# A change to a kernel

A Trainium2 kernel in Tile for eight cores. Each change is traced through the code before it is run; then its result is given, and at the end why.

## The inputs

From the reference program:

~~~python
D_MODEL = 1024
BATCH = 1
SEQ = 512
DEPTH = 1
CTX_LEN = 256
GRID_W = 64
GLA_HEADS = 4
GLA_KEY = D_MODEL // 2
GLA_VAL = D_MODEL
GLA_DK = GLA_KEY // GLA_HEADS
GLA_DV = GLA_VAL // GLA_HEADS
GLA_RANK = 16
GLA_CHUNK = 64
GLA_GATE_NORM = 16.0
CONV_D = D_MODEL
CONV_K = 31
SGU_D = D_MODEL
SGU_GROUPS = 8
SGU_GC = SGU_D // SGU_GROUPS
SGU_CHUNK = 128
N_BRANCH = 3
D_FF = ((8 * D_MODEL + 3 * 256 - 1) // (3 * 256)) * 256
IN_SPLITS = (GLA_KEY, GLA_KEY, GLA_VAL, 2 * GLA_RANK, GLA_VAL, 2 * CONV_D, 2 * SGU_D, N_BRANCH * D_MODEL)
IN_COLS = sum(IN_SPLITS)
EPS = 1e-6
kernel_name = 'hybrid_gla_conv_sgu_dit_block'
_first_inputs = setup_float32
_narrow_inputs = setup_float32
~~~

The reference program's inputs, by name, type and shape, before any split over the cores:

~~~text
x: bfloat16 [1, 512, 1024]
c: bfloat16 [1, 1024]
ctx: bfloat16 [1, 256, 1024]
c_ctx: bfloat16 [1024]
w_ada: bfloat16 [1, 1024, 6144]
b_ada: bfloat16 [1, 6144]
norm1_g: bfloat16 [1, 1024]
norm2_g: bfloat16 [1, 1024]
w_in: bfloat16 [1, 1024, 10272]
gla_a_up: bfloat16 [1, 2, 16, 512]
gla_a_b: bfloat16 [1, 2, 512]
gla_norm_g: bfloat16 [1, 1024]
w_o_gla: bfloat16 [1, 1024, 1024]
conv_w: bfloat16 [1, 31, 1024]
conv_b: bfloat16 [1, 1024]
conv_ln_g: bfloat16 [1, 1024]
conv_ln_b: bfloat16 [1, 1024]
w_o_conv: bfloat16 [1, 1024, 1024]
sgu_ln_g: bfloat16 [1, 1024]
sgu_ln_b: bfloat16 [1, 1024]
sgu_ws: bfloat16 [1, 8, 128, 128]
sgu_b: bfloat16 [1, 8, 128]
w_o_sgu: bfloat16 [1, 1024, 1024]
w_out: bfloat16 [1, 1024, 1024]
w_ffn_in: bfloat16 [1, 1024, 5632]
w_ffn_out: bfloat16 [1, 2816, 1024]
final_g: bfloat16 [1024]
~~~

## The kernel

This version passes the check below.

~~~python
import numpy as np
import ml_dtypes
from concourse import mybir
import concourse.bass as bass
BF = mybir.dt.bfloat16
F32 = mybir.dt.float32
A = mybir.AluOpType
ACT = mybir.ActivationFunctionType
AX = mybir.AxisListType
EPS = 1e-6
C8 = ("core_a", "core_b", "hbm")
C4 = ("core_a", "core_b")
D = 1024
T = 512
TC = 256
FM = (128, 128, 96)
def input_shard_spec():
    return {
        "conv_w": (None, None, C8),
        "conv_b": (None, C8),
        "sgu_ln_g": (None, C8),
        "sgu_ln_b": (None, C8),
        "gla_norm_g": (None, C8),
        "sgu_b": (None, C8, None),
        "sgu_ws": (None, C8, None, None),
        "gla_a_b": (None, None, C4),
        "gla_a_up": (None, None, None, C4),
    }
def _consts():
    i = np.arange(128)
    dirs = np.stack([i % 32 < 16, i % 32 > 15], axis=1)
    ident = np.eye(128)
    same = (i[:, None] // 64) == (i[None, :] // 64)
    mf = same & (i[:, None] <= i[None, :])
    mb = same & (i[:, None] > i[None, :])
    i32 = np.tile(np.eye(32), (4, 1))
    return np.concatenate([ident, dirs, mf, mb, i32, 0.5 * i32], axis=1).astype(ml_dtypes.bfloat16)
def kernel(tc, ins, outs):
    nc = tc.nc
    from contextlib import ExitStack
    with ExitStack() as es:
        sb = es.enter_context(tc.sbuf_pool(name="sb", bufs=1))
        wk = es.enter_context(tc.sbuf_pool(name="wk", bufs=2))
        w2 = es.enter_context(tc.sbuf_pool(name="w2", bufs=7))
        pp = es.enter_context(tc.psum_pool(name="pp", bufs=8))
        _body(tc, nc, ins, outs, sb, wk, w2, pp, es)
from contextlib import ExitStack
def _body(tc, nc, ins, outs, sb, wk, w2, pp, es):
    V, S, P = nc.vector, nc.scalar, nc.tensor
    out = outs[0]
    ins = {k: v[:] for k, v in ins.items()}
    def psum(shape, dt=F32):
        return pp.tile(shape, dt, tag="b", name="ps")
    x6 = es.enter_context(tc.sbuf_pool(name="x6", bufs=3))
    xp = [x6.tile([128, 2, D], BF, name="x6t") for t in range(3)]
    sp_order = [nc.sync.dma_start(out=xp[0][:], in_=ins["x"][0][0:256].rearrange("(t p) d -> p t d", p=128))]
    pid = nc.sync.partition_id()
    GA1 = sb.tile([128, 8, 4], F32, name="GA1")
    GA2 = sb.tile([128, 8, 4], F32, name="GA2")
    gS = sb.tile([128, 8, 8], F32, name="gS")
    cR = sb.tile([128, 8, 64], BF, name="cR")
    bR = sb.tile([128, 8, 64], BF, name="bR")
    oR = sb.tile([128, 8, 64], BF, name="oR")
    rR = sb.tile([128, 8, 64], BF, name="rR")
    GG = sb.tile([128, 8, 3, 64], BF, name="GG")
    gR = [GG[:].rearrange("p r b f -> p (r b) f")[:, 8 * i : 8 * i + 8, :] for i in range(3)]
    hR = [sb.tile([FM[j], 8, 64], BF, name="hR%d" % j) for j in range(3)]
    f4 = es.enter_context(tc.sbuf_pool(name="f4", bufs=4))
    e2 = es.enter_context(tc.sbuf_pool(name="e2", bufs=11))
    e1 = es.enter_context(tc.sbuf_pool(name="e1", bufs=8))
    w16 = es.enter_context(tc.sbuf_pool(name="w16", bufs=4))
    es1 = es.enter_context(ExitStack())
    state = {}
    def open_cc(stack, bufs):
        state["cc"] = stack.enter_context(
            tc.collective(replica_groups=[list(range(8))], shared_outs=[t if isinstance(t, bass.AP) else t[:] for t in bufs], sems=len(bufs))
        )
        state["sems"] = list(state["cc"].sems)
    open_cc(es1, [GA1, GA2, gS, cR, bR, oR, rR] + [GG[:, :, b, :] for b in range(3)])
    def a2a(dst, src):
        cc = state["cc"]
        s = state["sems"].pop(0)
        inc = cc.remote_dma_broadcast_einops(
            dst[:], src[:].rearrange("p (s f) -> p s f", s=8), remote_sem=s, rearrange="R p S f -> S p R f"
        )
        cc.wait_inc(s, inc, acquire=[dst[:]])
        return G.add(cc.last_trigger)
    def bcast(dst, src, pat):
        cc = state["cc"]
        s = state["sems"].pop(0)
        inc = cc.remote_dma_broadcast_einops(dst, src, remote_sem=s, repeat=pat)
        cc.wait_inc(s, inc, acquire=[dst])
        return G.add(cc.last_trigger)
    PH = {}
    class Chain:
        last = None
        def __getattr__(self, nm):
            f = getattr(nc.gpsimd, nm)
            def g(*a, **k):
                return self.add(f(*a, **k))
            return g
        def add(self, i):
            if self.last is not None:
                nosync(i.ins, self.last.ins)
            self.last = i
            return i
    G = Chain()
    def nosync(a, b):
        tc.add_manual_dep(
            a, b.name, mybir.DependencyInfo(mybir.DependencyClass.NoSync, mybir.DependencyReason.DATA), reason="act table"
        )
    def phase(n, name, after):
        p = S.preload_act_table_set(name)
        PH[n] = (p, [])
        for m in after:
            for i in PH[m][1]:
                nosync(p.ins, i.ins)
            nosync(p.ins, PH[m][0].ins)
    def act(n, *a, **k):
        i = S.activation(*a, **k)
        nosync(i.ins, PH[n][0].ins)
        PH[n][1].append(i)
        return i
    def spdma(**k):
        d = nc.sync.dma_start(**k)
        if sp_order:
            nosync(d.ins, sp_order[-1].ins)
        sp_order.append(d)
        return d
    w_in = ins["w_in"][0]
    w_ada = ins["w_ada"][0]
    def wslice(src, off, n, name):
        t = w2.tile([128, 8, n], BF, name="w2k") if n <= 128 else (x6 if n == 352 else sb).tile([128, 8, n], BF, name="x6t" if n == 352 else name)
        spdma(out=t[:], in_=src[:, bass.ds(off, n)].rearrange("(k p) c -> p k c", p=128))
        return t
    phase(0, "exp_and_others", [])
    cst = nc.inline_tensor(_consts(), name="cst")
    idt = sb.tile([128, 130], BF, name="idt")
    CR = sb.tile([16, 128], BF, name="CR")
    nc.scalar.dma_start(out=CR[0:8, :], in_=ins["c"].rearrange("o (k p) -> (o k) p", p=128))
    nc.scalar.dma_start(out=CR[8:16, :], in_=ins["c_ctx"].rearrange("(k p) -> k p", p=128))
    nc.scalar.dma_start(out=idt[:], in_=cst[:, 0:130])
    NCST = 256 + 64
    CST = sb.tile([128, NCST], BF, name="CST")
    ident = idt[:, 0:128]
    maskf = CST[:, 0:128]
    maskb = CST[:, 128:256]
    scant = sb.tile([128, T], BF, name="scant")
    V.memset(scant[:], 1.0)
    V.memset(scant[:, ::64], 0.0)
    scanm = scant[:]
    i32 = CST[:, 256:288]
    i32h = CST[:, 288:320]
    E1 = sb.tile([58, 128], BF, name="E1")
    xb = [xp[t // 2][:, t % 2, :] for t in range(6)]
    def xload(i, src):
        return spdma(out=xp[i][:], in_=src.rearrange("(t p) d -> p t d", p=128))
    nc.scalar.dma_start(out=xp[1][:], in_=ins["x"][0][256:512].rearrange("(t p) d -> p t d", p=128))
    nc.scalar.dma_start(out=E1[0:8, :], in_=ins["norm1_g"].rearrange("o (k p) -> (o k) p", p=128))
    nc.scalar.dma_start(out=E1[8:56, :], in_=ins["b_ada"][0].rearrange("(k p) -> k p", p=128))
    nc.scalar.dma_start(out=E1[56:58, :], in_=ins["gla_a_b"][0])
    wA1 = f4.tile([128, 8, 256], BF, name="f4t")
    spdma(out=wA1[:], in_=w_ada[:, bass.ds(pid * 256, 256)].rearrange("(k p) c -> p k c", p=128))
    aup = sb.tile([128, 2, 128], BF, name="aup")
    aupc = sb.tile([128, 128], BF, name="aupc")
    for j in range(4):
        nc.gpsimd.dma_start(out=aupc[32 * j : 32 * j + 32, :], in_=ins["gla_a_up"][0].rearrange("d q c -> (d q) c"))
    NR = 31 + 3 + 16
    VR = sb.tile([NR, 128], BF, name="VR")
    r0 = 0
    rows = {}
    def vrow(name, src, n):
        nonlocal r0
        rows[name] = r0
        G.dma_start(out=VR[r0 : r0 + n, :], in_=src)
        r0 += n
    q_off = (pid // 2) * 128
    wa = sb.tile([128, 8, 32], BF, name="wa")
    spdma(out=wa[:], in_=w_in[:, 2048:2080].rearrange("(k p) c -> p k c", p=128))
    wq = wslice(w_in, q_off, 128, "wq")
    wa_dma = sp_order[-1]
    xload(2, ins["ctx"][0])
    spdma(out=CST[:], in_=cst[:, 130:])
    wkk = wslice(w_in, q_off + 512, 128, "wkk")
    wv = wslice(w_in, pid * 128 + 1024, 128, "wv")
    wc2 = wslice(w_in, pid * 128 + 4128, 128, "wc2")
    wc1 = wslice(w_in, pid * 128 + 3104, 128, "wc1")
    wr = wslice(w_in, pid * 128 + 2080, 128, "wr")
    wsv = wslice(w_in, pid * 128 + 6176, 128, "wsv")
    wsr = sb.tile([128, 128], BF, name="wsr")
    spdma(out=wsr[:], in_=ins["sgu_ws"][0, 0])
    srow = sb.tile([1, 256], BF, name="srow")
    spdma(out=srow[:, 0:128], in_=ins["sgu_ln_b"])
    spdma(out=srow[:, 128:256], in_=ins["sgu_b"][0])
    wsu = wslice(w_in, pid * 128 + 5152, 128, "wsu")
    wgt = wslice(w_in, pid * 384 + 7200, 384, "wgt")
    wg = [wgt[:, :, b * 128 : b * 128 + 128] for b in range(3)]
    hTt = [sb.tile([128, 2, T], BF, name="hTt%d" % i) for i in range(4)]
    hct = [e2.tile([128, 4, TC], BF, name="e2t") for i in range(2)]
    def hT(k, sl=slice(0, T)):
        return hTt[k // 2][:, k % 2, sl]
    def hc(k, sl=slice(0, TC)):
        return hct[k // 4][:, k % 4, sl]
    win = []
    NWIN = [2]
    def paced(**k):
        d = spdma(**k)
        win.append(d)
        if len(win) > NWIN[0]:
            tc.add_manual_dep(
                d.ins,
                win[-1 - NWIN[0]].ins.name,
                mybir.DependencyInfo(mybir.DependencyClass.Sync, mybir.DependencyReason.DATA),
                reason="room for the exchanges between the loads",
            )
        return d
    def big(src):
        t = w16.tile([128, 8, D], BF, name="w16t")
        v = src.rearrange("(k p) c -> p k c", p=128)
        for i in range(4):
            paced(out=t[:, 2 * i : 2 * i + 2, :], in_=v[:, 2 * i : 2 * i + 2, :])
        return t
    xown = sb.tile([128, T], BF, name="xown")
    fgb = sb.tile([128, T], BF, name="fgb")
    for i in range(2):
        spdma(out=xown[64 * i : 64 * i + 64, :], in_=ins["x"][0][bass.ds(pid * 64, 64), i * T : i * T + T])
        spdma(out=fgb[64 * i : 64 * i + 64, :], in_=ins["final_g"][i * T : i * T + T].unsqueeze(0).to_broadcast([64, T]))
    fold = sb.tile([128, 128], F32, name="fold")
    wo = [big(ins["w_o_sgu"][0])]
    wA2 = w2.tile([128, 4, 256], BF, name="w2k"), w2.tile([128, 4, 256], BF, name="w2k")
    wA2b = w2.tile([128, 4, 256], BF, name="w2k"), w2.tile([128, 4, 256], BF, name="w2k")
    wA2 = (wA2, wA2b)
    for j in range(2):
        for i in range(2):
            spdma(
                out=wA2[j][i][:],
                in_=w_ada[i * 512 : i * 512 + 512, bass.ds(pid * 512 + 2048 + j * 256, 256)].rearrange(
                    "(k p) c -> p k c", p=128
                ),
            )
    wo += [big(ins["w_o_conv"][0])]
    wo += [big(ins["w_o_gla"][0])]
    wout = big(ins["w_out"][0])
    NWIN[0] = 3
    wfg = x6.tile([128, 8, 352], BF, name="x6t")
    wfu = x6.tile([128, 8, 352], BF, name="x6t")
    for w_, off in ((wfg, 0), (wfu, 2816)):
        for i in range(2):
            paced(
                out=w_[:, 4 * i : 4 * i + 4, :],
                in_=ins["w_ffn_in"][0][512 * i : 512 * i + 512, bass.ds(pid * 352 + off, 352)].rearrange(
                    "(k p) c -> p k c", p=128
                ),
            )
    v2w = sb.tile([128, T], BF, name="v2w")
    V.memset(v2w[:], 0.0)
    ones_b = sb.tile([128, 128], BF, name="ones_b")
    V.memset(ones_b[:], 1.0)
    ones_c = sb.tile([128, 1], BF, name="ones_c")
    V.memset(ones_c[:], 1.0)
    moments = sb.tile([128, 2], BF, name="moments")
    V.memset(moments[:, 0:1], -1.0 / D)
    V.memset(moments[:, 1:2], 1.0 / D)
    mhalf = sb.tile([128, 4], F32, name="mhalf")
    V.memset(mhalf[:], -0.5)
    epst = sb.tile([128, 1], F32, name="epst")
    V.memset(epst[:], EPS)
    def rsqrt(dst, src, mul=1.0 / D):
        G.tensor_scalar(dst, src, mul, EPS, A.mult, A.add)
        return G.tensor_tensor(dst, dst, mhalf[0 : dst.shape[0], 0 : dst.shape[1]], A.pow)
    def spread(vals, n):
        dg = wk.tile([64, n, 64], BF, name="dg")
        V.tensor_tensor(
            dg[:], ident[0:64, 0:64].unsqueeze(1).to_broadcast([64, n, 64]), vals.unsqueeze(2).to_broadcast([64, n, 64]), A.mult
        )
        ps = psum([128, n, 64])
        state["spread"] = P.matmul(
            ps[:].rearrange("p a b -> p (a b)"), ones_b[0:64, :], dg[:].rearrange("p a b -> p (a b)"), start=True, stop=True
        )
        return ps
    ones_r = sb.tile([1, 128], BF, name="ones_r")
    V.memset(ones_r[:], 1.0)
    hcp = sb.tile([128, 8, 94], BF, name="hcp")
    V.memset(hcp[:], 0.0)
    a_sb = sb.tile([128, T + TC], BF, name="a_sb")
    v2 = e2.tile([128, 4, 2, 128], BF, name="e2t")
    V.memset(v2[:], 0.0)
    wps = psum([128, T])
    for i in range(9):
        P.matmul(wps[:], ones_b[:], v2w[:], start=True, stop=True)
    ce = sb.tile([16, 128], F32, name="ce")
    act(0, ce[:], CR[:], ACT.Tanh, scale=0.5)
    CS = sb.tile([16, 128], BF, name="CS")
    V.scalar_tensor_tensor(CS[:], ce[:], 1.0, CR[:], A.add, A.mult)
    ps = psum([128, 16], BF)
    P.transpose(ps[:], CS[:], ident[0:16, 0:16])
    CT = sb.tile([128, 2, 8], BF, name="CT")
    ctc = V.tensor_scalar_mul(CT[:].rearrange("p a b -> p (a b)"), ps[:], 0.5)
    pa = psum([128, 2, 2])
    for i in range(2):
        for k in range(8):
            pal = P.matmul(pa[:, i, :], wA1[:, k, i * 128 : i * 128 + 128], CT[:, :, k], start=(k == 0), stop=(k == 7))
    sA1 = sb.tile([128, 4], F32, name="sA1")
    sA1c = V.tensor_copy(sA1[:], pa[:].rearrange("p a b -> p (a b)"))
    bcast(GA1[:], sA1[:], "R p f -> S p R f")
    tc.add_manual_dep(
        wa_dma.ins,
        sA1c.ins.name,
        mybir.DependencyInfo(mybir.DependencyClass.Sync, mybir.DependencyReason.DATA),
        reason="loads behind the first exchange",
    )
    def vt(nm, n=1, o=0):
        return VT[:, rows[nm] + o : rows[nm] + o + n]
    VT = sb.tile([128, NR], F32, name="VT")
    for i in range(11):
        i_ = P.matmul(wps[:], ones_b[:], v2w[:], start=True, stop=True)
        if i == 0:
            nosync(i_.ins, pal.ins)
    ss = sb.tile([128, 6], F32, name="ss")
    rs = sb.tile([128, 6], F32, name="rs")
    a1 = sb.tile([128, 8, 2], F32, name="a1")
    sh1 = sb.tile([128, 8, 2], F32, name="sh1")
    ET = sb.tile([128, 58], F32, name="ET")
    def mod1():
        ps = psum([128, 58], BF)
        P.transpose(ps[:], E1[:], ident[0:58, 0:58])
        etc_ = V.tensor_copy(ET[:], ps[:])
        nosync(etc_.ins, state["scl0"].ins)
        return etc_
    def mod2():
        gav = GA1[:].rearrange("p r (i x) -> p (r i) x", i=2)
        i_ = V.tensor_tensor(sh1[:], gav[:, 0:8, :], ET[:, 8:16].unsqueeze(2).to_broadcast([128, 8, 2]), A.add)
        nosync(i_.ins, state["scl1"].ins)
        V.scalar_tensor_tensor(
            a1[:], gav[:, 8:16, :], 1.0, ET[:, 16:24].unsqueeze(2).to_broadcast([128, 8, 2]), A.add, A.add
        )
        a1i = V.tensor_tensor(a1[:], a1[:], ET[:, 0:8].unsqueeze(2).to_broadcast([128, 8, 2]), A.mult)
        return a1i
    def normal(i):
        for t in (2 * i, 2 * i + 1):
            junk = hTt[t % 4][:].rearrange("p a b -> p (a b)")
            if t % 2 == 0:
                sqa = S.activation(junk, xb[t], ACT.Square, accum_out=ss[:, t : t + 1])
            else:
                sq = V.scalar_tensor_tensor(junk, xb[t], 1.0, xb[t], A.mult, A.mult, accum_out=ss[:, t : t + 1])
                nosync(sq.ins, (ctc if i == 0 else sA1c).ins)
        rsqrt(rs[:, 2 * i : 2 * i + 2], ss[:, 2 * i : 2 * i + 2])
        for t in (2 * i, 2 * i + 1):
            scl = V.tensor_scalar(xb[t], xb[t], rs[:, t : t + 1], None, A.mult)
            if t == 2:
                nosync(scl.ins, mod1().ins)
        state["scl%d" % i] = scl
        return sqa, scl
    normal(0)
    sqa, scl = normal(1)
    a1i = mod2()
    vrow("conv_w", ins["conv_w"][0], 31)
    for nm in ("conv_b", "sgu_ln_g", "gla_norm_g"):
        vrow(nm, ins[nm], 1)
    cnb = f4.tile([128, 2, D], BF, name="f4t")
    DGc = cnb[:, 0, :].rearrange("p (a b) -> p a b", b=128)
    gbr = cnb[0:2, 1, :]
    G.dma_start(out=gbr[0:1, :], in_=ins["conv_ln_g"])
    G.dma_start(out=gbr[1:2, :], in_=ins["conv_ln_b"])
    for nm in ("norm2_g", "conv_ln_g"):
        vrow(nm, ins[nm].rearrange("o (k p) -> (o k) p", p=128), 8)
    pT = [psum([128, 2, T], BF) for kk in range(3)]
    pT3 = [psum([128, T], BF) for j in range(2)]
    def pt_(k):
        return pT[k // 2][:, k % 2, :] if k < 6 else pT3[k - 6][:]
    for th_ in range(2):
        for k in range(8):
            for t in (2 * th_, 2 * th_ + 1):
                P.transpose(pt_(k)[:, t * 128 : t * 128 + 128], xb[t][:, k * 128 : k * 128 + 128], ident)
    for k in range(8):
        if k in (0, 1, 6):
            hact = S.activation(hT(k), pt_(k), ACT.Identity, bias=sh1[:, k, 0:1], scale=a1[:, k, 0:1])
        else:
            hlast = V.tensor_scalar(hT(k), pt_(k), a1[:, k, 0:1], sh1[:, k, 0:1], A.mult, A.add)
    def proj(w, m=128, src=None, n=T, at=8, hook=None, after=None):
        src = hT if src is None else src
        ps = psum([m, n])
        last = after
        for k in range(8):
            if k == at:
                last = hook()
            i_ = P.matmul(ps[:], w[:, k, 0:m], src(k), start=(k == 0), stop=(k == 7))
            if last is not None:
                nosync(i_.ins, last.ins)
                last = None
        state["pe"] = i_
        return ps
    phase(1, "softplus_and_others", [0])
    nosync(PH[1][0].ins, sqa.ins)
    LG = f4.tile([128, 2, T], F32, name="f4t")
    nab = sb.tile([128, 2], F32, name="nab")
    i_ = V.tensor_scalar_mul(nab[:], ET[:, 56:58], -1.0)
    nosync(i_.ins, a1i.ins)
    G.tensor_tensor(
        aup[:], aupc[:].unsqueeze(1).to_broadcast([128, 2, 128]), idt[:, 128:130].unsqueeze(2).to_broadcast([128, 2, 128]), A.mult
    )
    def proj_a(src, n):
        ps = psum([128, n])
        for k in range(8):
            c_ = 32 * (k % 4)
            i_ = P.matmul(
                ps[c_ : c_ + 32, :], wa[:, k, :], src(k), start=(k < 4), stop=(k > 3), tile_position=(0, c_),
                skip_group_check=True,
            )
            if k == 0:
                nosync(i_.ins, state["pe"].ins)
        state["pe"] = i_
        return ps
    pq = proj(wq)
    pa_ = proj_a(hT, T)
    asc = V.tensor_copy(a_sb[:, 0:T], pa_[:])
    def decay():
        for d in range(2):
            z = psum([128, T])
            i_ = P.matmul(z[:], aup[:, d, :], a_sb[:, 0:T], start=True, stop=True)
            act(1, LG[:, d, :], z[:], ACT.Softplus, scale=-1.0, bias=nab[:, d : d + 1])
        return i_
    pk = proj(wkk, at=4, hook=decay, after=state["pe"])
    junk = hct[0][:].rearrange("p a b -> p (a b)")
    i_ = S.activation(junk, xb[4], ACT.Square, accum_out=ss[:, 4:5])
    nosync(i_.ins, hact.ins)
    junk = hct[1][:].rearrange("p a b -> p (a b)")
    i_ = V.scalar_tensor_tensor(junk, xb[5], 1.0, xb[5], A.mult, A.mult, accum_out=ss[:, 5:6])
    nosync(i_.ins, hlast.ins)
    nosync(asc.ins, i_.ins)
    rsqrt(rs[:, 4:6], ss[:, 4:6])
    for t in (4, 5):
        i_ = V.tensor_scalar(xb[t], xb[t], rs[:, t : t + 1], None, A.mult)
        nosync(i_.ins, hlast.ins)
    for kk in range(2):
        ps = psum([128, 4, TC], BF)
        for j in range(4):
            for t in range(2):
                k = kk * 4 + j
                P.transpose(ps[:, j, t * 128 : t * 128 + 128], xb[4 + t][:, k * 128 : k * 128 + 128], ident)
        for j in range(4):
            k = kk * 4 + j
            if kk == 0:
                S.activation(hc(k), ps[:, j, :], ACT.Identity, bias=sh1[:, k, 1:2], scale=a1[:, k, 1:2])
            else:
                V.tensor_scalar(hc(k), ps[:, j, :], a1[:, k, 1:2], sh1[:, k, 1:2], A.mult, A.add)
    pv = psum([128, 4, 128])
    for t in range(4):
        for k in range(8):
            pvl = P.matmul(pv[:, t, :], hT(k, slice(t * 128, t * 128 + 128)), wv[:, k, :], start=(k == 0), stop=(k == 7))
    vt_ = e1.tile([128, 4, 128], BF, name="e1t")
    S.copy(vt_[:], pv[:])
    G.tensor_copy(v2[0:64, :, 0, :], vt_[0:64, :, :])
    G.tensor_copy(v2[64:128, :, 1, :], vt_[64:128, :, :])
    CL = e2.tile([128, 2, TC], F32, name="e2t")
    state["pe"] = pvl
    pca = proj_a(hc, TC)
    V.tensor_copy(a_sb[:, T : T + TC], pca[:])
    def decay_ctx():
        z = psum([128, 2, TC])
        for d in range(2):
            i_ = P.matmul(z[:, d, :], aup[:, d, :], a_sb[:, T : T + TC], start=True, stop=True)
        for d in range(2):
            act(1, CL[:, d, :], z[:, d, :], ACT.Softplus, scale=-1.0, bias=nab[:, d : d + 1])
        return i_
    pc2 = proj(wc2, at=3, hook=decay_ctx, after=state["pe"])
    phase(2, "exp_and_others", [1])
    ps = psum([128, NR], BF)
    P.transpose(ps[:], VR[:], ident[0:NR, 0:NR])
    V.tensor_copy(VT[:], ps[:])
    DG = sb.tile([128, 31, 32], BF, name="DG")
    G.tensor_tensor(
        DG[:],
        i32h.unsqueeze(1).to_broadcast([128, 31, 32]),
        vt("conv_w", 31).unsqueeze(2).to_broadcast([128, 31, 32]),
        A.mult,
    )
    th = wk.tile([128, T], BF, name="th")
    act(2, th[:], pc2[:], ACT.Tanh, scale=0.5)
    pc1 = proj(wc1)
    V.scalar_tensor_tensor(
        hcp[:, :, 15:79],
        th[:].rearrange("p (r w) -> p r w", w=64),
        1.0,
        pc1[:].rearrange("p (r w) -> p r w", w=64),
        A.add,
        A.mult,
    )
    BC = f4.tile([128, 2, T], F32, name="f4t")
    V.tensor_tensor_scan(BC[:, 0, :], scanm, LG[:, 0, :], 0.0, A.mult, A.add)
    V.tensor_tensor_scan(BC[:, 1, ::-1], scanm, LG[:, 1, ::-1], 0.0, A.mult, A.add)
    EB = f4.tile([128, 2, T], F32, name="f4t")
    EN = LG
    QE = e2.tile([128, 2, T], BF, name="e2t")
    KE = e2.tile([128, 2, T], BF, name="e2t")
    for d in range(2):
        act(2, EN[:, d, :], BC[:, d, :], ACT.Exp, scale=1.0 / 16)
        V.tensor_tensor(KE[:, d, :], pk[:], EN[:, d, :], A.mult)
    for d in range(2):
        act(2, EB[:, d, :], BC[:, d, :], ACT.Exp, scale=-1.0 / 16)
        V.scalar_tensor_tensor(QE[:, d, :], pq[:], 128.0**-0.5, EB[:, d, :], A.mult, A.mult)
    KD = e2.tile([128, 2, T], BF, name="e2t")
    for d in range(2):
        G.tensor_tensor(
            KD[:, d, :].rearrange("p (n c) -> p n c", c=64),
            KE[:, d, :].rearrange("p (n c) -> p n c", c=64),
            EB[:, d, :].rearrange("p (n c) -> p n c", c=64)[:, :, 63 if d == 0 else 0].unsqueeze(2).to_broadcast([128, 8, 64]),
            A.mult,
        )
    G.tensor_tensor(
        DGc,
        ident.unsqueeze(1).to_broadcast([128, 8, 128]),
        vt("conv_ln_g", 8).unsqueeze(2).to_broadcast([128, 8, 128]),
        A.mult,
    )
    for i in range(2):
        G.tensor_tensor(fold[:, 64 * i : 64 * i + 64], ident[:, 0:64], ident[:, 64:128], A.add)
    CB = e2.tile([128, 2, TC], F32, name="e2t")
    onest = sb.tile([128, TC], BF, name="onest")
    V.memset(onest[:], 1.0)
    for d in range(2):
        V.tensor_tensor_scan(CB[:, d, :], onest[:], CL[:, d, :], 0.0, A.mult, A.add)
    V.tensor_tensor(CB[:, 1, :], CB[:, 1, :], CL[:, 1, :], A.subtract)
    cbt = sb.tile([128, 1], F32, name="cbt")
    V.tensor_scalar_mul(cbt[:], CB[:, 0, TC - 1 : TC], -1.0 / 16)
    CW = CL
    act(2, CW[:, 0, :], CB[:, 0, :], ACT.Exp, scale=1.0 / 16, bias=cbt[:])
    act(2, CW[:, 1, :], CB[:, 1, :], ACT.Exp, scale=-1.0 / 16)
    pck = proj(wkk, 128, hc, TC)
    KC = e1.tile([128, 2, TC], BF, name="e1t")
    for d in range(2):
        V.tensor_tensor(KC[:, d, :], pck[:], CW[:, d, :], A.mult)
    pcv = psum([128, 2, 128])
    for t in range(2):
        for k in range(8):
            P.matmul(pcv[:, t, :], hc(k, slice(t * 128, t * 128 + 128)), wv[:, k, :], start=(k == 0), stop=(k == 7))
    vc = sb.tile([128, 2, 128], BF, name="vc")
    S.copy(vc[:], pcv[:])
    phase(3, "gelu_apprx_tanh_and_others", [2])
    psv = psum([128, 4, 128])
    for t in range(4):
        for k in range(8):
            P.matmul(psv[:, t, :], hT(k, slice(t * 128, t * 128 + 128)), wsv[:, k, :], start=(k == 0), stop=(k == 7))
    stS = sb.tile([128, 8], F32, name="stS")
    sv = e1.tile([128, 4, 128], BF, name="e1t")
    jk = sb.tile([128, 128], BF, name="jk")
    for t in range(4):
        act(3, sv[:, t, :], psv[:, t, :], ACT.Gelu_apprx_tanh, accum_out=stS[:, t : t + 1])
        V.scalar_tensor_tensor(jk[:], sv[:, t, :], 1.0, sv[:, t, :], A.mult, A.mult, accum_out=stS[:, 4 + t : 5 + t])
    bcast(gS[:], stS[:], "R p f -> S p R f")
    hg = sb.tile([128, 1], F32, name="hg")
    V.tensor_scalar_mul(hg[:], vt("gla_norm_g"), 0.5)
    pr = proj(wr)
    thr = wk.tile([128, T], BF, name="th")
    act(3, thr[:], pr[:], ACT.Tanh, scale=0.5)
    prg = sb.tile([128, T], BF, name="prg")
    V.tensor_scalar(prg[:], pr[:], hg[:], None, A.mult)
    sr = sb.tile([128, T], BF, name="sr")
    V.scalar_tensor_tensor(sr[:], thr[:], 1.0, prg[:], A.add, A.mult)
    a2a(rR, sr)
    ps = psum([128, 4, 128], BF)
    for d in range(2):
        for t in range(2):
            P.transpose(ps[:, d * 2 + t, :], KC[:, d, t * 128 : t * 128 + 128], ident)
    KCT = e1.tile([128, 4, 128], BF, name="e1t")
    V.tensor_copy(KCT[:], ps[:])
    ps = psum([128, 128], BF)
    P.transpose(ps[:], wsr[:], ident)
    wsT = sb.tile([128, 128], BF, name="wsT")
    V.tensor_copy(wsT[:], ps[:])
    ps = psum([128, 8, 128], BF)
    for d in range(2):
        for t in range(4):
            P.transpose(ps[:, d * 4 + t, :], KD[:, d, t * 128 : t * 128 + 128], ident)
    KT = e2.tile([128, 8, 128], BF, name="e2t")
    V.tensor_copy(KT[:], ps[:])
    pS0 = psum([128, 2, 128])
    for d in range(2):
        for t in range(2):
            P.matmul(pS0[:, d, :], KCT[:, d * 2 + t, :], vc[:, t, :], start=(t == 0), stop=(t == 1))
    SBt = [e2.tile([128, 8, 128], BF, name="e2t") for d in range(2)]
    for d in range(2):
        S.copy(SBt[d][:, 0 if d == 0 else 7, :], pS0[:, d, :])
    pcg = [psum([128, T]) for g in range(4)]
    for i in range(31):
        j = i % 4
        for g in range(4):
            rows_ = slice(32 * g, 32 * g + 32)
            P.matmul(
                pcg[g][32 * j : 32 * j + 32, :].rearrange("p (r w) -> p r w", w=64),
                DG[rows_, i, :],
                hcp[rows_, :, i : i + 64],
                start=(i < 4),
                stop=(i > 26),
                tile_position=(32 * g, 32 * j),
                skip_group_check=True,
            )
    cvs = x6.tile([128, 4, T], BF, name="x6t")
    for g in range(4):
        cvl = S.copy(cvs[:, g, :], pcg[g][:])
    ps = psum([1, 128])
    P.matmul(ps[:], ones_c[:], wsT[:], start=True, stop=True)
    rsum = sb.tile([1, 128], BF, name="rsum")
    V.tensor_copy(rsum[:], ps[:])
    AM = []
    for d in range(2):
        pA = psum([128, 4, 128])
        for t in range(4):
            sl = slice(t * 128, t * 128 + 128)
            P.matmul(pA[:, t, :], KE[:, d, sl], QE[:, d, sl], start=True, stop=True)
        am = e1.tile([128, 4, 128], BF, name="e1t")
        m = maskf if d == 0 else maskb
        V.tensor_tensor(am[:], pA[:], m.unsqueeze(1).to_broadcast([128, 4, 128]), A.mult)
        AM.append(am)
    ps = psum([128, 128])
    P.matmul(ps[:], srow[:, 0:128], rsum[:], start=True, stop=False)
    P.matmul(ps[:], ones_r[:], srow[:, 128:256], start=False, stop=True)
    TB = sb.tile([128, 128], F32, name="TB")
    V.tensor_copy(TB[:], ps[:])
    for i in (2,):
        pg = proj(wg[i])
        t = sb.tile([128, T], BF, name="gt%d" % i)
        gi = act(3, t[:], pg[:], ACT.Tanh, scale=0.5)
        if i == 2:
            nosync(gi.ins, cvl.ins)
        a2a(GG[:, :, i, :], t)
    pcv_ = psum([128, T])
    for g in range(4):
        i_ = P.matmul(
            pcv_[32 * g : 32 * g + 32, :], i32, cvs[:, g, :], start=True, stop=True, tile_position=(0, 32 * g),
            skip_group_check=True,
        )
        nosync(i_.ins, state["pe"].ins)
        state["pe"] = i_
    yc = sb.tile([128, T], BF, name="yc")
    S.activation(yc[:], pcv_[:], ACT.Identity, bias=vt("conv_b"))
    a2a(bR, yc)
    for half in range(2):
        for d in range(2):
            tp = half if d == 0 else 1 - half
            pU = psum([128, 2, 2, 128])
            for t2 in range(2):
                t = tp * 2 + t2
                i_ = P.matmul(
                    pU[:, t2, :, :], KT[:, d * 4 + t, :], v2[:, t, :, :], start=True, stop=True
                )
                nosync(i_.ins, state["pe"].ins)
            order = range(4) if d == 0 else range(3, -1, -1)
            for j in order:
                n = tp * 4 + j
                last = 7 if d == 0 else 0
                if n == last:
                    continue
                col = n * 64 + (63 if d == 0 else 0)
                V.scalar_tensor_tensor(
                    SBt[d][:, n + 1 if d == 0 else n - 1, :], SBt[d][:, n, :], EB[:, d, col : col + 1],
                    pU[:, j // 2, j % 2, :], A.mult, A.add,
                )
    sst = sb.tile([128, 8], F32, name="sst")
    V.tensor_reduce(sst[:], gS[:].rearrange("p r n -> p n r"), AX.X, A.add)
    V.tensor_scalar_mul(sst[:], sst[:], 1.0 / D)
    svar = sb.tile([128, 4], F32, name="svar")
    V.tensor_tensor(svar[:], sst[:, 0:4], sst[:, 0:4], A.mult)
    V.tensor_tensor(svar[:], sst[:, 4:8], svar[:], A.subtract)
    rsqrt(svar[:], svar[:], 1.0)
    psu = proj(wsu)
    su = sb.tile([128, T], BF, name="su")
    act(3, su[:], psu[:], ACT.Gelu_apprx_tanh)
    pa2 = psum([128, 4])
    for n in range(4):
        for k in range(8):
            P.matmul(
                pa2[:, n : n + 1],
                wA2[n // 2][k // 4][:, k % 4, (n % 2) * 128 : (n % 2) * 128 + 128],
                CT[:, 0, k : k + 1],
                start=(k == 0),
                stop=(k == 7),
            )
    ad2 = sb.tile([128, 4], F32, name="ad2")
    V.tensor_copy(ad2[:], pa2[:])
    bcast(GA2[:], ad2[:], "R p f -> S p R f")
    for i in (1,):
        pg = proj(wg[i])
        t = sb.tile([128, T], BF, name="gt%d" % i)
        gi = act(3, t[:], pg[:], ACT.Tanh, scale=0.5)
        if i == 2:
            nosync(gi.ins, cvl.ins)
        a2a(GG[:, :, i, :], t)
    bsq = wk.tile([128, 8, 64], BF, name="bsq")
    bs_ = V.tensor_tensor(bsq[:], bR[:], bR[:], A.mult)
    svn = e1.tile([128, 4, 128], BF, name="e1t")
    for t in range(4):
        V.tensor_scalar(svn[:, t, :], sv[:, t, :], sst[:, t : t + 1], svar[:, t : t + 1], A.subtract, A.mult)
    psp = psum([128, 4, 128])
    for t in range(4):
        P.matmul(psp[:, t, :], svn[:, t, :], wsT[:], start=True, stop=True)
    sp = e1.tile([128, 4, 128], BF, name="e1t")
    i_ = V.scalar_tensor_tensor(
        sp[:], psp[:], vt("sgu_ln_g"), TB[:].unsqueeze(1).to_broadcast([128, 4, 128]), A.mult, A.add
    )
    nosync(i_.ins, bs_.ins)
    oC = sb.tile([128, T], BF, name="oC")
    V.tensor_tensor(oC[:], sp[:].rearrange("p a b -> p (a b)"), su[:], A.mult)
    a2a(cR, oC)
    pst = psum([64, 3])
    for k in range(8):
        P.matmul(pst[:, 0:2], bR[:, k, :], moments[:], start=(k == 0), stop=(k == 7))
    for k in range(8):
        P.matmul(pst[:, 2:3], bsq[:, k, :], moments[:, 1:2], start=(k == 0), stop=(k == 7))
    cs = sb.tile([64, 3], F32, name="cs")
    V.tensor_copy(cs[:], pst[:])
    cvar = sb.tile([64, 1], F32, name="cvar")
    V.scalar_tensor_tensor(cvar[:], cs[:, 0:1], cs[:, 1:2], cs[:, 2:3], A.mult, A.add)
    rsqrt(cvar[:], cvar[:], 1.0)
    mrs = sb.tile([64, 2], BF, name="mrs")
    V.memset(mrs[:, 1:2], 1.0)
    V.tensor_tensor(mrs[:, 0:1], cs[:, 0:1], cvar[:], A.mult)
    po = psum([128, T])
    for t in range(4):
        for d in range(2):
            P.matmul(
                po[:, t * 128 : t * 128 + 128], vt_[:, t, :], AM[d][:, t, :], start=(t == 0 and d == 0), stop=False,
                skip_group_check=True,
            )
    for i in range(8):
        for d in range(2):
            n = i if d == 0 else 7 - i
            P.matmul(
                po[:, n * 64 : n * 64 + 64], SBt[d][:, n, :], QE[:, d, n * 64 : n * 64 + 64], start=False,
                stop=(i == 7 and d == 1), skip_group_check=True,
            )
    oraw = sb.tile([128, T], BF, name="oraw")
    S.copy(oraw[:], po[:])
    a2a(oR, oraw)
    for i in (0,):
        pg = psum([128, T])
        for k in range(8):
            if k == 4:
                pc = spread(cvar[:], 1)
                prow = psum([2, 64])
                P.matmul(prow[:], mrs[:], ident[0:64, 0:64], start=True, stop=True)
            P.matmul(pg[:], wg[i][:, k, :], hT(k), start=(k == 0), stop=(k == 7))
        t = sb.tile([128, T], BF, name="gt%d" % i)
        gi = act(3, t[:], pg[:], ACT.Tanh, scale=0.5)
        if i == 2:
            nosync(gi.ins, cvl.ins)
        a2a(GG[:, :, i, :], t)
    phase(4, "silu_and_others", [3])
    row = sb.tile([2, 64], BF, name="row")
    V.tensor_copy(row[:], prow[:])
    yn = e1.tile([128, 8, 64], BF, name="e1t")
    V.tensor_tensor(yn[:], bR[:], pc[:, 0:1, :].to_broadcast([128, 8, 64]), A.mult)
    osq = wk.tile([128, 8, 64], BF, name="bsq")
    V.tensor_tensor(osq[:], oR[:], oR[:], A.mult)
    og = e1.tile([128, 8, 64], BF, name="e1t")
    og_ = V.tensor_tensor(og[:], oR[:], rR[:], A.mult)
    sec = sb.tile([128, 32], F32, name="sec")
    V.tensor_tensor(sec[:], GA2[:].rearrange("p r f -> p (r f)"), ET[:, 24:56], A.add)
    a2 = sb.tile([128, 8], F32, name="a2")
    V.scalar_tensor_tensor(a2[:], sec[:, 16:24], 1.0, vt("norm2_g", 8), A.add, A.mult)
    V.tensor_scalar_mul(sec[:, 0:8], sec[:, 0:8], 0.5)
    wfo = []
    wfo_v = ins["w_ffn_out"][0].rearrange("(r f) c -> f r c", f=352)
    def load_wfo(j, after=None, t=None, pieces=range(4), m=2):
        if t is None:
            t = w16.tile([128, 8, D], BF, name="w16t")
            wfo.append(t)
        for i in pieces:
            d = paced(
                out=t[0 : FM[j], m * i : m * i + m, :], in_=wfo_v[128 * j : 128 * j + FM[j], m * i : m * i + m, :]
            )
            if after is not None and i == pieces[0]:
                tc.add_manual_dep(
                    d.ins,
                    after.ins.name,
                    mybir.DependencyInfo(mybir.DependencyClass.Sync, mybir.DependencyReason.DATA),
                    reason="loads behind the exchange",
                )
    load_wfo(0, pieces=range(2), m=1)
    def branch(w, src, between={}):
        py = psum([128, 8, 64])
        last = None
        for m in range(8):
            if m in between:
                last = between[m]()
            for k in range(8):
                i_ = P.matmul(py[:, m, :], w[:, k, m * 128 : m * 128 + 128], src[:, k, :], start=(k == 0), stop=(k == 7))
                if last is not None:
                    nosync(i_.ins, last.ins)
                    last = None
        return py
    oB = e1.tile([128, 8, 64], BF, name="e1t")
    ors = sb.tile([64, 4], F32, name="ors")
    def conv_norm():
        pn = psum([128, 8, 64])
        for k in range(8):
            P.matmul(
                pn[:, k, :], gbr[:, k * 128 : k * 128 + 128], row[:], start=(k == 0), stop=False, skip_group_check=True
            )
        for k in range(8):
            last = P.matmul(pn[:, k, :], DGc[:, k, :], yn[:, k, :], start=False, stop=(k == 7), skip_group_check=True)
        act(4, oB[:], pn[:], ACT.Silu)
        return last
    def gla_norm():
        pst = psum([64, 4])
        for n in range(4):
            for k in range(2):
                P.matmul(pst[:, n : n + 1], osq[:, 2 * n + k, :], ones_c[:], start=(k == 0), stop=(k == 1))
        state["ors"] = V.tensor_scalar(ors[:], pst[:], 1.0 / 256, EPS, A.mult, A.add)
        G.tensor_tensor(ors[:], ors[:], mhalf[0:64, :], A.pow)
    def norms():
        gla_norm()
        return conv_norm()
    py = branch(wo[0], cR, {5: norms})
    yacc = e2.tile([128, 8, 64], F32, name="e2t")
    i_ = V.scalar_tensor_tensor(yacc[:], gR[2][:], 1.0, py[:], A.add, A.mult)
    nosync(i_.ins, state["ors"].ins)
    es1.close()
    gh01 = [f4.tile([128, 2, 8, 128], BF, name="f4t") for i in range(2)]
    gh = [gh01[p // 2][:, p % 2, :, :] for p in range(4)]
    RW = sb.tile([1, 8, 64], BF, name="RW")
    go = [f4.tile([128, 8, 256], BF, name="f4t") for i in range(2)]
    open_cc(es, gh + [RW] + hR + go)
    gb = []
    dgs = []
    for n, o in (("g1b", 0), ("g2b", 24)):
        dg = e2.tile([128, 8, 128], BF, name="e2t")
        G.tensor_tensor(
            dg[:],
            ident.unsqueeze(1).to_broadcast([128, 8, 128]),
            sec[:, o : o + 8].unsqueeze(2).to_broadcast([128, 8, 128]),
            A.mult,
        )
        dgs.append(dg)
    oA = e1.tile([128, 8, 64], BF, name="e1t")
    def gla_scale():
        prs = spread(ors[:], 4)
        state["oA"] = V.tensor_tensor(
            oA[:].rearrange("p (a b) c -> p a b c", b=2),
            og[:].rearrange("p (a b) c -> p a b c", b=2),
            prs[:].unsqueeze(2).to_broadcast([128, 4, 2, 64]),
            A.mult,
        )
    py = branch(wo[1], oB, {2: gla_scale})
    yt = e2.tile([128, 8, 64], F32, name="e2t")
    V.scalar_tensor_tensor(yt[:], gR[1][:], 1.0, py[:], A.add, A.mult)
    prev = V.tensor_tensor(yacc[:], yacc[:], yt[:], A.add)
    yb = e1.tile([128, 8, 64], BF, name="e1t")
    for i in range(2):
        sl = slice(4 * i, 4 * i + 4)
        py = psum([128, 4, 64])
        for m in range(4):
            for k in range(8):
                c0 = (4 * i + m) * 128
                P.matmul(py[:, m, :], wo[2][:, k, c0 : c0 + 128], oA[:, k, :], start=(k == 0), stop=(k == 7))
        y2 = wk.tile([128, 4, 64], F32, name="y2")
        i_ = V.scalar_tensor_tensor(y2[:], gR[0][:, sl, :], 1.0, py[:], A.add, A.mult)
        nosync(i_.ins, prev.ins)
        prev = V.tensor_tensor(yb[:, sl, :], y2[:], yacc[:, sl, :], A.add)
    def folded(src, nm):
        ps = psum([128, 1])
        for i in range(3):
            P.matmul(ps[:], fold[:], src[:, i : i + 1], start=(i == 0), stop=(i == 2))
        r = sb.tile([128, 1], F32, name="fr" + nm)
        state["eps"] = V.tensor_scalar(r[:], ps[:], 1.0 / D, EPS, A.mult, A.add)
        G.tensor_tensor(r[:], r[:], mhalf[:, 0:1], A.pow)
        return r
    PARTS = ((0, 192), (192, 192), (384, 128))
    rts = sb.tile([128, T], F32, name="rts")
    jns = yc
    def residual(pz, g, base, name):
        h = e2.tile([128, T], F32, name="e2t")
        q_ = sb.tile([128, 4], F32, name=name + "q")
        parts = [slice(c0, c0 + n) for c0, n in PARTS]
        vl = []
        for i, sl in enumerate(parts):
            vl.append(V.tensor_tensor(rts[:, sl], pz[i][:], g[:, sl], A.mult))
            vl.append(V.tensor_tensor(h[:, sl], rts[:, sl], base[:, sl], A.add))
            if i < 2:
                S.activation(jns[:, sl], h[:, sl], ACT.Square, accum_out=q_[:, i : i + 1])
            else:
                vl.append(
                    V.scalar_tensor_tensor(jns[:, sl], h[:, sl], 1.0, h[:, sl], A.mult, A.mult, accum_out=q_[:, i : i + 1])
                )
        vl = [vl[i] for i in (0, 2, 1, 4, 3, 5, 6)]
        for a, b in zip(vl[1:], vl):
            nosync(a.ins, b.ins)
        return h, folded(q_, name)
    def rowmat(dg):
        ps = psum([128, T])
        for i in range(2):
            i_ = P.matmul(
                ps[64 * i : 64 * i + 64, :],
                ones_b[:, 0:64],
                dg[:, 4 * i : 4 * i + 4, :].rearrange("p a b -> p (a b)"),
                start=True,
                stop=True,
                skip_group_check=True,
            )
        t = e2.tile([128, T], F32, name="e2t")
        S.copy(t[:], ps[:])
        gb.append(t)
    rowmat(dgs[0])
    h1 = e2.tile([128, T], F32, name="e2t")
    hb = e1.tile([128, T], BF, name="e1t")
    q1 = sb.tile([128, 5], F32, name="q1")
    a2v = a2[:].rearrange("p (h c) -> p c h", h=2)
    pz = [psum([128, 128]) for p in range(4)]
    wl, dv = [], []
    def chain(i_):
        if dv:
            nosync(i_.ins, dv[-1].ins)
        dv.append(i_)
        return i_
    def pe(i_):
        if wl:
            nosync(i_.ins, wl[-1].ins)
        wl.append(i_)
        return i_
    def product(p):
        for k in range(8):
            for i in range(2):
                c0 = i * T + p * 128
                pe(P.matmul(
                    pz[p][64 * i : 64 * i + 64, :], yb[:, k, :], wout[:, k, c0 : c0 + 128], start=(k == 0), stop=(k == 7),
                    skip_group_check=True,
                ))
    def rows_of(p):
        sl = slice(128 * p, 128 * p + 128)
        chain(V.tensor_tensor(rts[:, sl], pz[p][:], gb[0][:, sl], A.mult))
        chain(V.tensor_tensor(hb[:, sl], rts[:, sl], xown[:, sl], A.add))
        G.tensor_tensor(h1[:, sl], rts[:, sl], xown[:, sl], A.add)
        S.activation(jns[:, sl], h1[:, sl], ACT.Square, accum_out=q1[:, p : p + 1])
    def send(p):
        sl = slice(128 * p, 128 * p + 128)
        pt = psum([128, 2, 64], BF)
        pe(P.transpose(pt[:].rearrange("p a b -> p (a b)"), hb[:, sl], ident))
        hm = sb.tile([128, 2, 64], BF, name="hm%d" % p)
        i_ = chain(V.tensor_tensor(hm[:], pt[:], a2v[:, p, :].unsqueeze(2).to_broadcast([128, 2, 64]), A.mult))
        bcast(gh[p], hm[:].rearrange("p a b -> p (a b)"), "R p f -> S p R f")
        return i_
    sh2 = sb.tile([128, 8, 32], BF, name="sh2")
    G.tensor_scalar(sh2[:], sec[:, 8:16].unsqueeze(2).to_broadcast([128, 8, 32]), 1.0 / 32, None, A.mult)
    bgu = sb.tile([128, 6], F32, name="bgu")
    V.memset(bgu[:], 0.0)
    bsh = [sb.tile([128, 352], BF, name="bsh%d" % i) for i in range(2)]
    def shift(wi):
        ps = psum([128, 352])
        for k in range(8):
            g = k % 4
            pe(P.matmul(
                ps[32 * g : 32 * g + 32, :], sh2[:, k, :], (wfg, wfu)[wi][:, k, :], start=(k < 4), stop=(k > 3),
                tile_position=(0, 32 * g), skip_group_check=True,
            ))
        S.copy(bsh[wi][:], ps[:])
    def shift_cols():
        ps = psum([128, 6])
        for wi in range(2):
            for j in range(3):
                pe(P.matmul(
                    ps[0 : FM[j], 3 * wi + j : 3 * wi + j + 1], bsh[wi][:, j * 128 : j * 128 + FM[j]], ones_c[:],
                    start=True, stop=True,
                ))
        for j in range(3):
            V.tensor_copy(bgu[0 : FM[j], j : j + 4 : 3], ps[0 : FM[j], j : j + 4 : 3])
    product(0)
    rows_of(0)
    product(1)
    rows_of(1)
    shift(0)
    hml = send(0)
    product(2)
    rows_of(2)
    send(1)
    product(3)
    rows_of(3)
    send(2)
    shift(1)
    send(3)
    load_wfo(0, hml, wfo[0], range(2, 8), 1)
    chain(V.tensor_reduce(q1[:, 4:5], q1[:, 0:4], AX.X, A.add))
    r1 = sb.tile([128, 1], F32, name="frh1")
    rb = sb.tile([1, 64], BF, name="rb")
    RB = e1.tile([128, T], BF, name="e1t")
    def fold_norm():
        ps = psum([128, 1])
        pe(P.matmul(ps[:], fold[:], q1[:, 4:5], start=True, stop=True))
        V.tensor_scalar(r1[:], ps[:], 1.0 / D, EPS, A.mult, A.add)
        G.tensor_tensor(r1[:], r1[:], mhalf[:, 0:1], A.pow)
    def send_norm():
        dg = sb.tile([64, 64], BF, name="dgr")
        V.tensor_scalar(dg[:], ident[0:64, 0:64], r1[0:64, :], None, A.mult)
        ps = psum([1, 64])
        pe(P.matmul(ps[:], ones_c[0:64, :], dg[:], start=True, stop=True))
        S.copy(rb[:], ps[:])
        bcast(RW[:], rb[:], "R p f -> S p R f")
    def norm_rows():
        ps = psum([128, T])
        pe(P.matmul(ps[:], ones_r[:], RW[:].rearrange("p a b -> p (a b)"), start=True, stop=True))
        S.copy(RB[:], ps[:])
    NWIN[0] = 4
    load_wfo(1, m=1, pieces=range(8))
    load_wfo(2, m=1, pieces=range(8))
    pgu = [[psum([FM[j], 8, 64]) for w_ in range(2)] for j in range(3)]
    for step, (ps_, js_) in enumerate((((0,), (0, 1, 2)), ((1,), (0, 1, 2)), ((2, 3), (0, 1, 2)))):
        for j in js_:
            for wi, w_ in enumerate((wfg, wfu)):
                if step == 0 and j == 0 and wi == 1:
                    fold_norm()
                if step == 1 and j == 0 and wi == 0:
                    send_norm()
                    rowmat(dgs[1])
                if step == 2 and j == 0 and wi == 0:
                    norm_rows()
                if step == 2 and j == 0 and wi == 1:
                    shift_cols()
                for p in ps_:
                    for hf in range(2):
                        k = 4 * hf + p
                        pe(P.matmul(
                            pgu[j][wi][:],
                            w_[:, k, j * 128 : j * 128 + FM[j]],
                            gh[p][:, :, 64 * hf : 64 * hf + 64],
                            start=(p == 0 and hf == 0),
                            stop=(p == 3 and hf == 1),
                        ))
    RBf = RB[:]
    for j in range(3):
        f_ = FM[j]
        tg = e2.tile([128, T], F32, name="e2t")
        i_ = V.tensor_tensor(tg[0:f_, :], pgu[j][0][:].rearrange("p a b -> p (a b)"), RBf[0:f_, :], A.mult)
        if j > 0:
            nosync(i_.ins, hl.ins)
        act(4, tg[0:f_, :], tg[0:f_, :], ACT.Silu, bias=bgu[0:f_, j : j + 1])
        tu = e2.tile([128, T], F32, name="e2t")
        V.tensor_tensor(tu[0:f_, :], pgu[j][1][:].rearrange("p a b -> p (a b)"), RBf[0:f_, :], A.mult)
        hid = e1.tile([f_, T], BF, name="e1t")
        hl = V.scalar_tensor_tensor(hid[:], tu[0:f_, :], bgu[0:f_, 3 + j : 4 + j], tg[0:f_, :], A.add, A.mult)
        a2a(hR[j], hid)
    pf = [psum([128, n]) for c0, n in PARTS]
    order = [(n, j, r) for j in (0, 1) for n in range(3) for r in range(8)]
    order += [(n, 2, r) for n in range(3) for r in range(5)]
    order += [(n, 2, r) for r in range(5, 8) for n in range(3)]
    last = None
    for n, j, r in order:
        o, nc_ = PARTS[n]
        for i in range(2):
            c0 = i * T + o
            i_ = P.matmul(
                pf[n][64 * i : 64 * i + 64, :],
                hR[j][:, r, :],
                wfo[j][0 : FM[j], r, c0 : c0 + nc_],
                start=(j == 0 and r == 0),
                stop=(j == 2 and r == 7),
                skip_group_check=True,
            )
            if last is not None:
                nosync(i_.ins, last.ins)
            last = i_
    h2, r2 = residual(pf, gb[1], h1, "h2")
    ov = out[0].rearrange("(r t) (h i c) -> i h t r c", t=64, h=2, i=2)
    i_ = V.tensor_tensor(h2[:], h2[:], fgb[:], A.mult)
    nosync(i_.ins, state["eps"].ins)
    for i in range(2):
        so = sb.tile([128, 256], BF, name="so%d" % i)
        sl = slice(256 * i, 256 * i + 256)
        if i == 0:
            V.tensor_scalar(so[:], h2[:, sl], r2[:], None, A.mult)
        else:
            S.activation(so[:], h2[:, sl], ACT.Copy, scale=r2[:])
        bcast(go[i][:], so[:], "R p f -> S p R f")
    for i in range(2):
        for hf in range(2):
            nc.sync.dma_start(out=ov[i, hf], in_=go[i][64 * hf : 64 * hf + 64, :, :])
~~~

## The check

Each version is built for the chip and then run in the instruction-level simulator with its race detector on. The run must end, and the outputs must be finite and agree with the reference within bounds. A version can fail by a data race, a semaphore race, a deadlock, NaN or inf, wrong values, a read of memory that it has not written, or a refusal by the build. The simulator fills memory that was never written with NaN and refuses most reads of bytes that still belong to an earlier tile. Tile gives a tile its slot at its first write; tiles of one tag take their slots in the order in which the code first writes them, while other ready work may be reordered; a deadlock over slots is found when the kernel is built. The race detector takes semaphore waits and drains, with what follows from them, as order. Queue order serves between TensorE's matmuls and transposes, except in the row-tile case below; on another engine it does not order a compute instruction's write after an earlier compute instruction's read, whatever the distance. It also counts as data races, when nothing orders them, two engines on one PSUM bank and 32-partition quadrant, reads included; two matmuls from different row tiles of one tiling mode into one bank and quadrant; and two Pool instructions in which different Q7 cores both read or both write the same 16 partitions, the cores being counted from each operand's start partition. A wait on an engine's compute instruction covers its earlier compute instructions. Most reads of SBUF or PSUM bytes last written under another tensor's name are refused, padding included.

## Change 1, to the kernel above

~~~diff
--- before.py
+++ after.py
@@ -2,6 +2,9 @@
 import ml_dtypes
 from concourse import mybir
 import concourse.bass as bass
+from concourse.libnrt import PhysicalAddress
+from concourse.replica_groups import get_dma_mask_from_physical
+from concourse.kernels.custom_comms.subchip_allgather import logical_to_physical_core_id
 BF = mybir.dt.bfloat16
 F32 = mybir.dt.float32
 A = mybir.AluOpType
@@ -1061,14 +1064,31 @@
     ov = out[0].rearrange("(r t) (h i c) -> i h t r c", t=64, h=2, i=2)
     i_ = V.tensor_tensor(h2[:], h2[:], fgb[:], A.mult)
     nosync(i_.ins, state["eps"].ins)
-    for i in range(2):
-        so = sb.tile([128, 256], BF, name="so%d" % i)
-        sl = slice(256 * i, 256 * i + 256)
-        if i == 0:
-            V.tensor_scalar(so[:], h2[:, sl], r2[:], None, A.mult)
-        else:
-            S.activation(so[:], h2[:, sl], ACT.Copy, scale=r2[:])
-        bcast(go[i][:], so[:], "R p f -> S p R f")
+    so = sb.tile([128, 2, 256], BF, name="so")
+    V.tensor_scalar(so[:, 0, :], h2[:, 0:256], r2[:], None, A.mult)
+    S.activation(so[:, 1, :], h2[:, 256:512], ACT.Copy, scale=r2[:])
+    cc = state["cc"]
+    arrived = [state["sems"].pop(0) for i in range(2)]
+    def phys(core, arm):
+        return logical_to_physical_core_id(core, arm.node_id_4, trn_type="TRN2")
+    for arm in tc.SwitchCoreId([mybir.EngineType.Pool], n=128):
+        rank = arm.logical % 8
+        root = arm.logical - rank
+        dst = phys(root, arm)
+        pa = PhysicalAddress.from_phys(dst)
+        for i in range(2):
+            cc.remote_dma_fused([
+                bass.RemoteDMATransfer(
+                    dma_engine_mask=get_dma_mask_from_physical(arm.pa.phys, dst),
+                    srcs=[so[:, i, :]],
+                    dsts=[bass.Dst(go[i][:, rank, :], rid=pa.rid, pnc=pa.pnc, write_sem=arrived[i].sem)],
+                    alu_op=bass.HOSTGEN_ALU_COPY,
+                )
+            ])
+        if rank == 0:
+            for i in range(2):
+                n = sum(get_dma_mask_from_physical(phys(root + r, arm), dst).bit_count() for r in range(8))
+                cc.wait_inc(arrived[i], n, acquire=[go[i][:]])
     for i in range(2):
         for hf in range(2):
             nc.sync.dma_start(out=ov[i, hf], in_=go[i][64 * hf : 64 * hf + 64, :, :])
~~~

### Trace

1. The hunks, in order.
- Imports: `PhysicalAddress`, `get_dma_mask_from_physical`, `logical_to_physical_core_id`. No buffer is touched.
- Staging: tiles `so0` and `so1` of [128, 256] become one `so` of [128, 2, 256] in pool `sb`. VectorE writes `so[:, 0, :]`, ScalarE writes `so[:, 1, :]`.
- Semaphores: two `state["sems"].pop(0)` calls move from `bcast` into the list `arrived`.
- Sending: two `bcast(go[i][:], so[:], "R p f -> S p R f")` calls become, inside `tc.SwitchCoreId([Pool], n=128)`, two `cc.remote_dma_fused` calls per arm. Their destination is `go[i][:, rank, :]` on the core `phys(root, arm)`.
- Waiting: `cc.wait_inc(arrived[i], n, acquire=[go[i][:]])` stands under `if rank == 0:`.
- The four stores `nc.sync.dma_start(out=ov[i, hf], in_=go[i][64 * hf : 64 * hf + 64, :, :])` are unchanged, and lie outside the switch.

2. Space and shapes of `so`. Two tiles of 256 bf16 are 512 B each per partition, 1024 B in all. The new tile is 2 x 256 x 2 = 1024 B. There is no growth. `h2[:, 0:256]` is [128, 256] against `so[:, 0, :]` of [128, 256], and the second half has the same shape. The operands are SBUF on both engines, the scalar `r2[:]` is [128, 1], and both writes are bf16 into SBUF. This closes.

3. Order of the halves. Is there a hazard with two engines in one tile? VectorE writes bytes 0 to 511 of each row and ScalarE bytes 512 to 1023. The ranges are disjoint and no PSUM is involved. `so` is written once and never reused, since `sb` has `bufs=1` and the name occurs once. Each transfer takes `srcs=[so[:, i, :]]`, so transfer 0 needs the VectorE write and transfer 1 the ScalarE one, both printed before the switch. This closes at the source, as far as Tile tracks `srcs`.

4. Count of semaphores. The second collective is opened with `gh + [RW] + hR + go`, that is 4 + 1 + 3 + 2 = 10, with `sems=len(bufs)`. Pops: `send(0)` to `send(3)` take 4, `send_norm` takes 1, the loop over `j` with `a2a(hR[j], hid)` takes 3, and `arrived` takes 2. The total is 10, and the last two are the ones the old `bcast` calls took. No list runs empty and no semaphore is shared by two buffers.

5. The arms by hand. Logical core 0: `rank` = 0, `root` = 0; it sends `so[:, i, :]` to its own `go[i][:, 0, :]`. Core 3: `rank` = 3, `root` = 0, destination `go[i][:, 3, :]` on core 0. Core 7: destination `go[i][:, 7, :]` on core 0. Core 8, if it existed in the run, would begin the next group with `root` = 8. `go[i]` is [128, 8, 256], so index `rank` 0 to 7 stays in bounds, and the slice [128, 256] matches the source. On core 0, the eight writers cover rows 0 to 7 of dim 1, hence all of `go[i]`.

6. The wait on core 0. `n` adds `get_dma_mask_from_physical(phys(root + r, arm), dst).bit_count()` over r = 0 to 7, the same mask expression that each sender uses, with `arm.pa.phys` for its own core. The count is one per mask bit per sender. Can the wait be met by other increments? `arrived[0]` and `arrived[1]` are separate and each has only these eight senders, so the full sum requires all of them. How the library scales increments is not shown, and the Trainium skill does not say; on the printed lines the sum is consistent.

7. Slot release at the destination. Can a sender write into core 0's `go` while an older tile still lives there? `go` is in `shared_outs` of the collective opened by `open_cc(es, ...)`, as before. Whether `remote_dma_fused` waits for the receiver's ready signal like the einops broadcast is in unseen code. No finding is drawn.

8. Pool order. `bcast` ended in `G.add(cc.last_trigger)`, and the new code adds nothing to `G`. The last `G` instruction before it is the `A.pow` in `folded`, which produces `r2`. Both writes to `so` read `r2`, and the transfers read `so`, so the data order survives without the chain.

9. Cores other than 0. What writes `go` there? The old `bcast` sent with pattern `"R p f -> S p R f"`, one copy to every receiver, and each core then waited for its own `go`. Now core 3's arm executes two sends to core 0 and nothing else: `rank == 0` is false, so no `wait_inc` is emitted in that arm. No core's transfer names `phys(3)` as `dst`, since `dst = phys(root, arm)` and `root` is 0 for all eight. A search for another writer of `go` finds only `open_cc` and the four stores. So `go[0]` and `go[1]` receive no byte on cores 1 to 7.

10. Do those cores read it? The closing loop `for i in range(2): for hf in range(2): nc.sync.dma_start(...)` is at function level, outside the switch and without a test on `pid` or `rank`. Core 3 therefore issues `in_=go[0][0:64, :, :]` and the other three as well: 64 partitions x 4096 B each. The switch lists only `mybir.EngineType.Pool`, so it does not gate SyncE's stores either.

11. What the bytes hold on core 3. Tag `f4t` has four slots of 8 x 256 x 2 = 4096 B. Its tiles are `wA1`, `cnb`, `LG`, `BC`, `EB`, two of `gh01`, two of `go`: nine tiles for four slots. Four of the first five have filled every slot before the last four come. `wA1` is 8 x 256 x 2 = 4096 B, `cnb` 2 x 1024 x 2 = 4096 B, and `LG`, `BC`, `EB` 2 x 512 x 4 = 4096 B each. So the two slots given to `go` hold bytes of earlier tiles. Core 3's stores read bytes last written under another tensor's name, which the simulator refuses.

12. Could the build's view of `acquire` save it? `acquire=[go[i][:]]` in the arm with `rank == 0` can make the builder treat `go` as written, so the kernel may build. It moves no bytes on core 3: at run time that arm is not taken there. The read also does not wait on arrival, so even a check limited to values would see old gates or weights in the outputs of seven cores.

13. Deadlock on cores 1 to 7: they have no wait on `arrived`, so none of them blocks for ever. Core 0 waits for senders that each reach their arm after `so`. No cycle shows.

14. Weighing. Steps 2 to 6 and 8 close; step 7 rests on unseen code. Steps 9 to 11 give a fault that holds on every schedule: on seven cores the final stores read `go`, which only core 0 has received. The check's refusal of a foreign-name read comes before any comparison of values. A pass would require that cores 1 to 7 are not simulated or checked there, which no printed line provides. The forecast is a refused read of bytes that still hold another tile's data.

Verdict before the run: it reads memory that it has not written, or goes out of bounds (chance of passing: 17 in 100).

### Result

The version read memory that it had not written, or went out of bounds.

~~~text
concourse.bass_interp.WorkerFailure: Worker process crashed during simulation: 2 (exit code 1), 3 (exit code 1), 4 (exit code 1), 5 (exit code 1), 6 (exit code 1), 7 (exit code 1), 8 (exit code 1)
Worker 2 raised RuntimeError: Attempt to read data for sbuf tensor f4t_1179 (id: 144) accessed memory that's potentially conflicting with
- f4t_541 (line 495, id: 88)
(The other workers' errors are in this exception's `raised`, and on stderr.)
~~~

## Trying a fix

Steps 9 to 11 found this fault. Workers 2 to 8 are the seven receivers without data; `f4t_1179` is likely a `go` tile, and `f4t_541` an earlier `f4t` tile. The four stores must run only where `rank == 0`, after each `wait_inc`.

~~~diff
--- before.py
+++ after.py
@@ -1090,5 +1090,5 @@
                 n = sum(get_dma_mask_from_physical(phys(root + r, arm), dst).bit_count() for r in range(8))
                 cc.wait_inc(arrived[i], n, acquire=[go[i][:]])
-    for i in range(2):
-        for hf in range(2):
-            nc.sync.dma_start(out=ov[i, hf], in_=go[i][64 * hf : 64 * hf + 64, :, :])
+            for i in range(2):
+                for hf in range(2):
+                    nc.gpsimd.dma_start(out=ov[i, hf], in_=go[i][64 * hf : 64 * hf + 64, :, :])
~~~

Cores 1 to 7 no longer read `go`, and on core 0 each store in the arm waits for that arm's count. The stores move to Pool because the switch covers Pool alone. No space or semaphore is added. The main risk is that the outputs of cores 1 to 7 are compared too, since they are now unwritten; the increments per mask bit also remain unproved. Together these leave the result about even. Chance of passing: 50 in 100.

The patched version passed the check.

The run confirms that stores inside the arm of `rank == 0` end the refused read; the patched version was not run on a chip. It cures the fault and keeps the send to one core. Cores 1 to 7 now store nothing in `out`, evidently not held against it. The cause's "must run only where `rank == 0`" is too strong: sending `go` to all cores would also supply the bytes, at the price of the change. The move to Pool was not tested alone.

## Why change 1 failed

The rule comes from the check: most reads of SBUF or PSUM bytes last written under another tensor's name are refused, as those here were. A declared arrival moves no bytes; the bytes must be written on the reader's own core. Before the change, `bcast` sent each core's `so` to all eight receivers, and each core's stores waited through `acquire=[dst]` for its own copy.

On a chip the failing version would likely run to its end, and seven cores would store stale bytes as output. Whether anyone uses their `out` is not printed, so harm is unclear.

The trace in hindsight. The forecast was right, and steps 9 to 11 decided it for the true cause.

Step 12 is false where it says "even a check limited to values would see old gates or weights in the outputs of seven cores". The patched version stores nothing on those cores and passes, so their outputs are evidently not held against it.

Step 13 is false where it says that cores 1 to 7 "have no wait on `arrived`". A reader of `go` after the join waits for the largest count that any arm announces, and the join pads the other arms up to that count. The stores on the seven cores therefore do wait, on a padded count behind which no bytes arrived, and this padding is why they do not block. Step 12's "The read also does not wait on arrival" is false for the same reason: the read waits, but on a count behind which no bytes stand.

Steps 6, 7 and 12 rested on library code that is not printed. The patched version uses the same sends and counts and passes, which settles steps 6 and 7 for the simulator only.

To carry over. When an all-to-all broadcast becomes a send to one core, check every later read of the destination on the other cores: an unguarded store there reads whatever the slot held before.
